# A change to a kernel

A Trainium2 kernel in raw Bass. Each change is traced through the code before it is run; then its result is given, and at the end why.

## The inputs

From the reference program:

~~~python
D_MODEL = 1024
BATCH = 1
SEQ = 512
DEPTH = 1
MEM_LEN = 256
MIX_WIDTH = D_MODEL
HGRN_WIDTH = MIX_WIDTH // 2
MLSTM_WIDTH = MIX_WIDTH - HGRN_WIDTH
HGRN_HEADS = 4
HGRN_HEAD_DIM = HGRN_WIDTH // HGRN_HEADS
MLSTM_HEADS = 4
MLSTM_HEAD_DIM = MLSTM_WIDTH // MLSTM_HEADS
CONV_WIDTH = 5
XATTN_HEADS = 4
XATTN_HEAD_DIM = D_MODEL // XATTN_HEADS
D_FF = 4 * D_MODEL
CHUNK = 64
NORM_EPS = 1e-6
MLSTM_FGATE_BIAS = 3.0
IN_SPLITS = (HGRN_WIDTH, HGRN_WIDTH, HGRN_WIDTH, HGRN_WIDTH, HGRN_WIDTH,
             MLSTM_WIDTH, MLSTM_WIDTH, MLSTM_WIDTH, MLSTM_WIDTH,
             MLSTM_HEADS, MLSTM_HEADS, MLSTM_HEADS, MLSTM_HEADS)
D_IN = 5 * HGRN_WIDTH + 4 * MLSTM_WIDTH + 4 * MLSTM_HEADS
ATT_HEADS = 8
ATT_KV_HEADS = 2
ATT_HEAD_DIM = 64
ATT_GROUP = ATT_HEADS // ATT_KV_HEADS
ATT_Q_DIM = ATT_HEADS * ATT_HEAD_DIM
ATT_KV_DIM = ATT_KV_HEADS * ATT_HEAD_DIM
WINDOW = 128
ATT_BLOCK = 128
ROPE_DIM = ATT_HEAD_DIM // 4
ROPE_THETA = 500000.0
GLA_HEADS = 4
EPS = 1e-6
def setup_inputs(seed=0):
    out = dict(first_inputs(seed))
    for name, value in second_inputs(seed + 1).items():
        if name != "x":
            out[name + "_2"] = value
    return out
def setup_inputs(seed=0):
    import zlib
    import numpy as np
    out = dict(_drawn_inputs(seed))
    spreads = {}
    factors = {'norm_xattn': 7.923,
     'norm_mem': 4.104,
     'mlstm_conv_b': 5.558,
     'attn_sink_2': 57.519,
     'norm_ple_2': 3.007}
    for name, (base, spread) in spreads.items():
        noise = np.random.default_rng([zlib.crc32(name.encode()), seed]).standard_normal(out[name].shape)
        drawn = base * np.exp(spread * noise) if base else spread * noise
        out[name] = __import__('jax').numpy.asarray(drawn.astype(out[name].dtype))
    for name, factor in factors.items():
        out[name] = (out[name] * factor).astype(out[name].dtype)
    return out
~~~

## The kernel

This version passes the check below. Parts that the changes do not touch are left out, as marked.

~~~python
from contextlib import ExitStack
from itertools import chain
import numpy as np
import concourse.bass as bass
from concourse import mybir
ALU = mybir.AluOpType
ACT = mybir.ActivationFunctionType
F32 = mybir.dt.float32
F32R = mybir.dt.float32r
I32 = mybir.dt.int32
AX = mybir.AxisListType
P = 128
S = 512
D = 1024
ST = S // P
KT = D // P
MEM = 256
MT_ = MEM // P
EPS = 1e-6
C = 128
CW = C + 1
H = 4
# ... lines 23 to 28 left out
XPANEL = 2048
# ... lines 30 to 67 left out
def build(nc, ctx, A, out):
# ... lines 69 to 75 left out
    arena = sb("arena", [P, ARENA])
# ... lines 77 to 100 left out
    small = sb("small", [P, 128])
    banks = [ctx.enter_context(nc.psum_tensor(f"bank{i}", [P, S], F32)) for i in range(8)]
    class Area:
        def __init__(self, at=0, of=None):
            self.at, self.of = at, arena if of is None else of
        def take(self, *dims):
            n = int(np.prod(dims))
            a = self.of[:, self.at:self.at + n]
            self.at += n
            assert self.at <= ARENA, self.at
            if len(dims) == 1:
                return a
            names = "abcdef"[:len(dims)]
            return a.rearrange(f"p ({' '.join(names)}) -> p {' '.join(names)}", **dict(zip(names, dims)))
# ... lines 115 to 119 left out
    def S_(name):
        if name not in sems:
            sems[name] = sem(name)
        return sems[name]
    def bank_claim(pe, n):
        if USE[n]:
            pe.wait_ge(bank_free[BANK[n]], USE[n])
        return banks[BANK[n]]
    def bank_ready(ins, n):
        ins.then_inc(bank_full[BANK[n]], 1)
    def bank_written(eng, n):
        eng.wait_ge(bank_full[BANK[n]], USE[n] + 1)
# ... lines 132 to 149 left out
    panels, parts = [], []
    PB = {}
    own_signals = split_count = 0
    part_used = sem("part_used")
    def add(w, c0, n, base, groups=4, k0=0, kt=KT, closes=True, split=True, count=4, opens=True):
# ... lines 155 to 157 left out
        first = len(parts)
# ... lines 159 to 167 left out
        panels.append(dict(parts=range(first, len(parts)), base=base, groups=groups, opens=opens))
    def stage(name, w, cols, base=None, **kw):
        PB[name] = len(panels)
# ... lines 171 to 226 left out
        before = p - 6 if p >= late + 6 else slot_user.get(p)
        if before is not None:
            part_done(eng, before)
    def part_done(eng, p):
        if parts[p]["bank"] is not None:
            bank_written(eng, parts[p]["bank"])
        else:
            eng.wait_ge(part_used, parts[p]["signal"])
# ... lines 235 to 247 left out
    for which in range(2):
        at = 0
        for name, _, _, count in COLUMNS[which]:
# ... lines 251 to 254 left out
        which, c = COL[name]
        return PT[:, which, c + i:c + i + 1]
    ss, ms, sd, rstd = small[:, 0:4], small[:, 4:8], small[:, 8:12], small[:, 12:16]
    gbias = PT[:, 1, P - 1:P]
    head_ss, head_r = rows[:, 2944:2976], rows[:, 2976:3008]
    sink = rows[:, 3008:3016]
    pos_f = rows[:, 3016:3020]
    sm_a, sm_b, sm_c, sm_d = (small[:, 32 + 16 * i:48 + 16 * i] for i in range(4))
# ... lines 263 to 265 left out
    a = Area()
    MIX = a.take(ST, D)
    GATE = a.take(ST, D)
    mixer_top = a.at
# ... lines 270 to 275 left out
    piece = [heads(a.take(H * C)) for _ in range(7)]
    GZ, FG, FT = (spare[:, XPANEL + S * i:XPANEL + S * i + S] for i in range(3))
    RA, RE, RM = GZ, FG, FT
    RNS = spare_r[:, XPANEL + 3 * S:XPANEL + 4 * S]
# ... lines 280 to 282 left out
    HKL = [heads(MIX[:, j, 512:1024]) for j in range(4)]
    HAT = [heads(GATE[:, j, 512:1024]) for j in range(2)]
    HKDT = [heads(GATE[:, 2 + j, 512:1024]) for j in range(2)]
    HQD = [heads(bc[:, 512 * i:512 * i + 512]) for i in range(2)]
    EG_ = [rows[:, 3044 + 4 * i:3048 + 4 * i] for i in range(2)] + [rows[:, 3060 + 4 * i:3064 + 4 * i] for i in range(2)]
    vm_at = mixer_top + 3 * H * S + 2 * H * ST * CW + ST * 512
    WG = Area(vm_at).take(KT, P)
    WGS = Area(vm_at + KT * P, arena_r).take(2, KT, P)
    CIN = X.rearrange("p j (a s) -> p (j a) s", s=S)
    b = Area(mixer_top)
    COUT = b.take(8, S)
    WT = b.take(2, ST, S)
    rows_at = b.at
    b.take(MT_, D)
# ... lines 297 to 299 left out
    b = Area(vm_at + ST * H * CW)
    NEAR = b.take(ST, 2, P)
    OFF = [b.take(3 * P) for _ in range(2)]
    b.take(2 * P)
    memx_at = b.at
# ... lines 305 to 311 stand in the diff
    var = small[:, 112:120].rearrange("p (w j) -> p w j", w=2)
    inv = small[:, 120:128].rearrange("p (w j) -> p w j", w=2)
    eps_ = small[:, 17:18]
    def first_act(act):
        act.wait_ge(S_("consts"), 1)
        act.activation(small[:, 19:20], eps_, ACT.Sqrt)
        for j in range(ST + 1):
            if j < ST:
                act.wait_ge(S_("x_in%d" % j), 16)
                act.activation(XS[:, j, :], X[:, j, :], ACT.Square, scale=1.0 / 32.0, accum_out=mean8[:, 0, 0, j:j + 1]).then_inc(S_("first_sq"), 1)
            if j:
                act.wait_ge(S_("first_sq"), j)
                act.activation(var[:, 0, j - 1:j], mean8[:, 0, 0, j - 1:j], ACT.Sqrt, bias=eps_).then_inc(S_("first_sd"), 1)
# ... lines 325 to 327 left out
    def first_dve(dve, link):
        for j in range(ST):
            dve.wait_ge(S_("first_sd"), j + 1)
            link(dve.reciprocal(inv[:, 0, j:j + 1], var[:, 0, j:j + 1]))
# ... lines 332 to 335 left out
    def first_pe(pe):
        pe.wait_ge(S_("ident"), 1)
        for j in range(ST):
            pe.wait_ge(S_("first_xs"), j + 1)
            for d in range(KT):
                bank = bank_claim(pe, BASE["norm_mix"] + d)
                ins = pe.transpose(bank[:, j * P:(j + 1) * P], XS[:, j, d * P:(d + 1) * P], ident[:, :])
                if j == ST - 1:
                    bank_ready(ins, BASE["norm_mix"] + d)
# ... lines 345 to 350 left out
    def router_act(act, added):
        act.activation(small[:, 19:20], eps_, ACT.Sqrt)
        for i in range(2):
            for j in range(ST):
                bank_done(act, added[i * ST + j])
                last = act.activation(half(XS, j, i), half(X, j, i), ACT.Square, scale=1.0 / 32.0, accum_out=mean8[:, 0, i, j:j + 1])
            if i:
                last.then_inc(S_("late_sq"), 1)
            for d in (4 * i, 4 * i + 2):
                bank = bank_take(act, BASE["norm_ffn"] + d)
                bank_release(act.activation(XTN[d], bank[:, :], ACT.Copy, scale=par("norm_ffn_2", d)), BASE["norm_ffn"] + d)
        late_root(act, 2)
        act.activation(small[:, 19:20], eps_, ACT.Exp)
    def scale_rows(act, j):
        for i in range(2):
            act.activation(eights(XS[:, j, :], i), in_order(half(X, j, i)), ACT.Copy, scale=inv[:, 0, j:j + 1]).then_inc(S_("rows_scaled"), 1)
# ... lines 367 to 396 left out
    def late_root(act, k):
        act.wait_ge(S_("late_ms"), k)
        act.activation(var[:, 0], var[:, 0], ACT.Sqrt, bias=eps_).then_inc(S_("late_sd"), 1)
# ... lines 400 to 419 left out
        bank = bank_take(dve, n)
        return dve.scalar_tensor_tensor(half(X, j, i), bank[:, :], inv[:, 0, j:j + 1], half(X, j, i), ALU.mult, ALU.add)
    def keep_busy(pe, n, count, cols=S):
        bank = bank_claim(pe, n)
        for _ in range(count):
# ... lines 425 to 435 left out
    def final_mix_act(act, added):
# ... lines 437 to 446 left out
        act.activation(var, var, ACT.Sqrt).then_inc(S_("fused_sd"), 1)
        act.wait_ge(S_("fused_r"), fth("n5"))
        for i in range(2):
            act.activation(half(XS, ST - 1, i), half(XS, ST - 1, i), ACT.Copy, scale=inv[:, 1, ST - 1:ST]).then_inc(S_("fused_xa"), 1)
        for d in range(KT):
            evac_hi(act, BASE["norm_mix2"] + d, XTS[:, 0, d, :], par("norm_mix_2", d))
    def final_mix_dve(dve, link, added):
# ... lines 454 to 462 left out
        dve.scalar_tensor_tensor(var[:, 1], var[:, 0], EPS, var[:, 1], ALU.mult, ALU.add).then_inc(S_("fused_ms"), 1)
        dve.wait_ge(S_("fused_sd"), fth("n5"))
        dve.reciprocal(inv, var).then_inc(S_("fused_r"), 1)
# ... lines 466 to 484 left out
    def product(pe, w, x, fm, toks=S, cn=512, ready=None):
        for _ in product_steps(pe, w, x, fm, toks, cn, ready):
            pass
    def product_steps(pe, w, x, fm, toks=S, cn=512, ready=None):
        panel = panels[w]
        for p in panel["parts"]:
            part = parts[p]
            if part["split"]:
                pe.wait_ge(S_("w_split"), part["split"])
                halves = [h.rearrange("p (k n) -> p k n", k=part["kp"]) for h in split_slot(p)]
                pairs = ((0, 0), (0, 1), (1, 0))
            else:
                pe.wait_ge(raw_full[p % 4], 16 * (p // 4 + 1))
                halves = [raw(p).rearrange("p (k n) -> p k n", k=part["kp"])]
                pairs = ((0, 0),)
            for kk in range(part["kp"] if ready is not None else 0):
                if isinstance(ready, Hidden):
                    pe.wait_ge(S_("ht_lo"), ready.first + part["k0"] + kk + 1)
                else:
                    bank_done(pe, ready[part["k0"] + kk])
            for g in range(panel["groups"]):
                n = panel["base"] + g
                opens = p == panel["parts"][0] and panel["opens"]
                bank = bank_claim(pe, n) if opens else banks[BANK[n]]
                for kk in range(part["kp"]):
                    k = part["k0"] + kk
                    for a, b in pairs:
                        if fm:
                            W_, x_ = halves[a][:, kk, g * P:(g + 1) * P], x[b][:, k, 0:toks]
                            dst = bank[:, 0:toks]
                        else:
                            j, c0 = g % ST, g // ST * 512
                            x_, W_ = halves[a][:, kk, c0:c0 + cn], x[b][:, k, j * P:(j + 1) * P]
                            dst = bank[:, 0:cn]
                        first = opens and kk == 0 and (a, b) == (0, 0)
                        final = part["bank"] is not None and kk == part["kp"] - 1 and (a, b) == pairs[-1]
                        ins = pe.matmul(dst, W_, x_, start=first, stop=final)
                if part["bank"] is not None:
                    bank_ready(ins, n)
                elif g == panel["groups"] - 1:
                    ins.then_inc(part_used, 1)
                yield
    def product_by_tile(pe, w, x):
        panel = panels[w]
        for j in range(ST):
            n = panel["base"] + j
            bank = bank_claim(pe, n)
            for p in panel["parts"]:
                part = parts[p]
# ... lines 534 to 540 left out
            bank_ready(ins, n)
# ... lines 542 to 544 left out
    def split_parts_of(pool, link, name, count=None, skip=0, takes_over=False):
        todo = [p for w in range(PB[name], next_stage(name)) for p in panels[w]["parts"] if parts[p]["split"]]
        if takes_over:
            pool.wait_ge(S_("w_split"), parts[todo[skip]]["split"] - 1)
        for p in todo[skip:None if count is None else skip + count]:
            pool.wait_ge(raw_full[p % 4], 16 * (p // 4 + 1))
            slot_free(pool, p)
            hi, lo = split_slot(p)
            link(pool.tensor_tensor(hi, raw(p), small[:, 18:19].to_broadcast([P, hi.shape[1]]), ALU.add))
            pool.tensor_tensor(lo, raw(p), hi.bitcast(F32), ALU.subtract).then_inc(S_("w_split"), 1)
            split_turn[0] += 1
    def split_hi(act, name, at, upto):
        todo = [p for w in range(PB[name], next_stage(name)) for p in panels[w]["parts"]]
        for p in todo[at[0]:upto]:
            act.wait_ge(raw_full[p % 4], 16 * (p // 4 + 1))
            slot_free(act, p)
            act.activation(split_slot(p)[0], raw(p), ACT.Copy).then_inc(S_("w_hi"), 1)
        at[0] = max(at[0], upto)
    def split_lo(pool, link, name, at, upto):
        todo = [p for w in range(PB[name], next_stage(name)) for p in panels[w]["parts"]]
        for p in todo[at[0]:upto]:
            hi, lo = split_slot(p)
            pool.wait_ge(S_("w_hi"), HI[p])
            pool.tensor_tensor(lo, raw(p), hi.bitcast(F32), ALU.subtract).then_inc(S_("w_split"), 1)
            split_turn[0] += 1
        at[0] = max(at[0], upto)
# ... lines 571 to 578 stand in the diff
            return w[:, :, k, :]
        return w[:, :, k // 4, (k % 4) * P:(k % 4 + 1) * P]
    def run_steps(steps, count):
        for _ in range(count):
            next(steps, None)
    def gates_product(pe, w, bank, n, count):
# ... lines 585 to 588 left out
        bank_ready(ins, n)
    turned = {"act": 0, "dve": 0}
    def evac_hi(act, n, dst, gain=1.0, toks=S):
        bank = bank_take(act, n)
        act.activation(dst, bank[:, 0:toks], ACT.Copy, scale=gain).then_inc(S_("x_hi"), 1)
        turned["act"] += 1
    def evac_lo(dve, n, dst, hi, gain=1.0, toks=S):
        turned["dve"] += 1
        dve.wait_ge(S_("x_hi"), turned["dve"])
        bank_release(dve.scalar_tensor_tensor(dst, banks[BANK[n]][:, 0:toks], gain, hi.bitcast(F32), ALU.mult, ALU.subtract), n)
# ... lines 599 to 627 left out
    hg_panels = PB["proj_m"]
# ... lines 629 to 694 left out
    def hg_act(act, link, hi):
        done = [0]
        def keys_of(m):
# ... lines 698 to 700 left out
            act.activation(HK, NLK[:, d, :, c * C:(c + 1) * C], ACT.Exp, scale=-1.0).then_inc(S_("h_k"), 1)
# ... lines 702 to 706 left out
        for m in range(2 * ST):
            d, i, c = chunk_of(m)
            cv = hg_view(CH, d, c)
            for l, b in enumerate(LEVELS):
# ... lines 711 to 713 left out
                act.activation(q, q, ACT.Exp, scale=1.0 if d == 0 else -1.0)
                k = hg_half(HKL[g % 4], b, d)
                act.activation(k, k, ACT.Exp, scale=-1.0 if d == 0 else 1.0).then_inc(S_("h_e"), 1)
                if l < 4:
                    hg_evacuate(act, done, hg_steps(m, l))
                    split_hi(act, "proj_m", hi, hg_parts(hg_steps(m, l)))
                if l == 2:
                    if m >= 2:
                        bank_written(act, hg_bank["out", m - 2, 0])
# ... lines 723 to 729 left out
                elif l == 4:
                    if i < ST - 1:
                        bank_written(act, hg_bank["keys", carried(m)[-1], 0] if carried(m) else BASE["gz"])
# ... lines 733 to 739 left out
                    split_hi(act, "proj_m", hi, hg_parts(hg_steps(m, l)))
            if i < ST - 1:
# ... lines 742 to 744 left out
                if used:
                    bank_written(act, hg_bank["state", used[-1], 0])
                bank_release(act.activation(HKDT[m % 2], bank[:, :].rearrange("p (h s) -> p h s", h=H), ACT.Copy), n)
        assert done[0] == 8
        act.wait_ge(S_("fg"), 1)
        link(act.activation(FT[0:64, :], FG[0:64, :], ACT.Abs))
        link(act.activation(FT[0:64, :], FT[0:64, :], ACT.Exp, scale=-1.0))
        act.activation(FT[0:64, :], FT[0:64, :], ACT.Ln, bias=1.0).then_inc(S_("ln_m"), 1)
        split_hi(act, "proj_m", hi, 14)
# ... lines 754 to 759 stand in the diff
            d, i, c = chunk_of(m)
            if m >= 2:
                pool.wait_ge(S_("h_kd"), len(carried(m - 1)))
            pool.tensor_tensor(HW[m % 2], hg_view(CH, d, c), NLK[:, d, :, c * C:(c + 1) * C],
                               ALU.add if d == 0 else ALU.subtract).then_inc(S_("h_w"), 1)
# ... lines 765 to 767 left out
        split_lo(pool, link, "proj_m", lo, 1)
        pool.wait_ge(S_("h_kl"), 1)
        for m in range(2 * ST):
            d, i, c = chunk_of(m)
            for l, b in enumerate(LEVELS):
                g = m * NL + l
                if g >= 4:
                    bank_written(pool, hg_bank["level", (g - 4) // NL, (g - 4) % NL])
                pool.tensor_tensor(hg_compact(g, b), hg_half(hg_view(CH, d, c), b, 1 - d), hg_ref(d, c, b), ALU.subtract)
                pool.tensor_tensor(hg_half(HKL[g % 4], b, d), hg_half(HW[m % 2], b, d), hg_ref(d, c, b), ALU.subtract).then_inc(S_("h_d"), 1)
                if 1 <= l <= 5:
                    split_lo(pool, link, "proj_m", lo, hg_parts(hg_steps(m, l - 1)))
                if l == 3 and m == 0:
                    bank_written(pool, BASE["gz"])
# ... lines 782 to 787 stand in the diff
        return fn(slice(32, 36), slice(None, None, -1))
    def hg_dve(dve, link):
        def query(m, l):
            d, i, c = chunk_of(m)
            g, b = m * NL + l, LEVELS[l]
# ... lines 793 to 815 left out
        def out(m):
# ... lines 817 to 819 left out
            o = MIX[:, c, 0:512]
# ... lines 821 to 839 left out
        bank = bank_take(dve, n)
# ... lines 841 to 866 left out
        for j in range(ST):
            n = BASE["proj_m"] + 8 + j
# ... lines 869 to 877 left out
    spread = lambda h, d: BASE["spread"] + 2 * h + d
    score = lambda h, s: BASE["mlstm"] + 2 * ST * h + s
    cell_out = lambda h, t: BASE["mlstm"] + 2 * ST * h + ST + t
    heads_of = lambda x, half: x.rearrange("p (c r) -> p c r", r=2 * H)[:, :, H * half:H * half + H]
    def off_cols(s, d):
# ... lines 883 to 888 stand in the diff
        turn_pe(pe, MEMX, MT_, BASE["norm_mem"])
        product(pe, PB["xk"], MEMTS, fm=True, toks=MEM, ready=range(BASE["norm_mem"], BASE["norm_mem"] + KT))
        pe.wait_ge(S_("rows"), 1)
        n = BASE["gates"]
        bank = bank_claim(pe, n)
        for i, r in enumerate((RA, RE)):
# ... lines 895 to 909 stand in the diff
                for _ in steps:
                    pass
            pe.wait_ge(S_("conv"), 4 * (h // 2 + 1))
            for s in range(ST):
                n = score(h, s)
                bank = bank_claim(pe, n)
                bank_ready(pe.matmul(bank[:, :], COUT[:, 4 + h, s * P:(s + 1) * P], COUT[:, h, :], start=True, stop=True), n)
                run_steps(steps, (0, 1, 0, 1)[s])
            if h + 1 < H:
                spread_rows(h + 1)
# ... lines 920 to 922 left out
            bank_done(pe, score(h, ST - 1))
            for t in range(ST):
                n = cell_out(h, t)
                bank = bank_claim(pe, n)
# ... lines 927 to 931 left out
                bank_ready(ins, n)
                run_steps(steps, t % 2)
        turned = [BASE["turn_a"] + d for d in range(4)] + [BASE["turn_b"] + d for d in range(4)]
        steps = product_steps(pe, PB["out1"], XB, fm=False, ready=turned)
        run_steps(steps, 6)
        for i in range(4):
            pe.wait_ge(S_("mix_b"), i + 1)
            mix_turn(pe, BASE["turn_b"] + i, 4 + i, 1)
            run_steps(steps, i < 2)
        for _ in steps:
            pass
    def mix_turn(pe, n0, d0, count=4):
        for i in range(count):
            bank = bank_claim(pe, n0 + i)
            for j in range(ST):
                ins = pe.transpose(bank[:, j * P:(j + 1) * P], MIX[:, j, (d0 + i) * P:(d0 + i + 1) * P], ident[:, :])
            bank_ready(ins, n0 + i)
    def conv_centre(act, part):
        for at, i in enumerate(CONV[part]):
            n = BASE["conv%d" % part] + at
            bank = bank_claim(act, n)
            bank_ready(act.activation(bank[:, :], CIN[:, i, :], ACT.Identity, scale=par("conv_w", 16 + i), bias=par("conv_b", i)), n)
    def conv_silu(act, part):
        for at, i in enumerate(CONV[part]):
            n = BASE["conv%d" % part] + at
            act.wait_ge(S_("conv_y"), 4 * part + at + 1)
            ins = act.activation(COUT[:, i, :], banks[BANK[n]][:, :], ACT.Silu)
            bank_release(ins, n)
        act.drain().then_inc(S_("conv"), 4)
    def conv_taps(dve, link, part, taps):
        for j in taps:
            lo, hi = max(0, 2 - j), min(S, S + 2 - j)
            for at, i in enumerate(CONV[part]):
                n = BASE["conv%d" % part] + at
                bank = bank_take(dve, n)
                last = dve.scalar_tensor_tensor(bank[:, lo:hi], CIN[:, i, lo + j - 2:hi + j - 2], par("conv_w", 8 * j + i), bank[:, lo:hi], ALU.mult, ALU.add)
            link(last)
        if taps[-1] == 4:
            dve.sem_inc(S_("conv_y"), 4)
    def head_squares(act, h):
        bank_done(act, cell_out(h, ST - 1))
        for c in range(ST):
            ins = act.activation(COUT[:, h, c * C:(c + 1) * C], MIX[:, c, 512 + h * C:512 + (h + 1) * C], ACT.Square,
                                 accum_out=head_ss[:, 2 * H * c + H + h:2 * H * c + H + h + 1])
        return ins
    def mix_act(act, link, hi):
        for i in range(8):
# ... lines 979 to 995 stand in the diff
        hi = [2]
        split_hi(act, "xk", hi, 3)
        conv_centre(act, 1)
        split_hi(act, "xk", hi, 4)
# ... lines 1000 to 1010 stand in the diff
        bank = bank_take(act, n)
        for i, dst in enumerate((ATM, ETM)):
# ... lines 1013 to 1027 stand in the diff
            act.activation(NEAR, NEAR, ACT.Exp)
            for s in range(ST):
                g = h * ST + s
                if g >= 2:
                    bank_done(act, score((g - 2) // ST, (g - 2) % ST))
                for d in range(2):
                    cols, part = off_cols(s, d)
                    if cols.stop > cols.start:
                        ins = act.activation(OFF[s % 2][:, part], banks[BANK[spread(h, d)]][:, cols], ACT.Exp, bias=ATM[:, s, 32 * d + h:32 * d + h + 1])
                ins.then_inc(S_("dexp"), 1)
                if s == 1 and h:
                    if h >= 2:
                        for k in range(MT_):
                            n = BASE["xv"] + 2 * (h - 2) + k
                            bank = bank_take(act, n)
# ... lines 1043 to 1048 stand in the diff
        for j in range(ST):
            bank_done(act, BASE["proj_m"] + 12 + j)
# ... lines 1051 to 1059 stand in the diff
        for k in range(4):
            n = BASE["xk%d" % i] + k
            bank = bank_take(act, n)
            bank_release(act.activation(XK[:, 4 * i + k, :], bank[:, 0:MEM], ACT.Copy), n)
    def mix_pool(pool, link):
        split_parts_of(pool, link, "xk", count=2)
        bank_done(pool, hg_bank["out", 2 * ST - 1, 0])
        link(pool.memset(sel[:, :, :], 0.0))
        link(pool.affine_select(out=sel[:, :, :], in_=sel[:, :, :], compare_op=ALU.not_equal, fill=1.0, base=0,
                                pattern=[[-32, 2], [-1, 4], [0, P]], channel_multiplier=1))
# ... lines 1070 to 1086 stand in the diff
            bank_release(dve.tensor_tensor(GATE[:, j, 512:1024], bank[:, :], bc[:, 1536:2048], ALU.add), n)
        for j in range(ST):
            gate_b(j)
        for d in range(KT):
            evac_lo(dve, BASE["norm_mem"] + d, MEMTS[1][:, d, :], MEMTS[0][:, d, :], par("norm_mem", d), MEM)
        link(dve.tensor_scalar(RNS[0:64, :], RM[0:64, :], -1.0, None, ALU.mult))
        dve.scalar_tensor_tensor(RNS[64:128, :], RM[0:64, :], -1.0, RNS[0:64, :].bitcast(F32), ALU.mult, ALU.subtract)
# ... lines 1094 to 1104 stand in the diff
            for d in range(2):
                bank_take(dve, spread(h, d))
            for s in range(ST):
                b = slice(s * P, (s + 1) * P)
                for d in range(2):
                    ins = dve.scalar_tensor_tensor(NEAR[:, s, d, :], banks[BANK[spread(h, d)]][:, b], ATM[:, s, 32 * d + h:32 * d + h + 1],
                                                   band[:, 2 * d, :], ALU.add, ALU.min)
            ins.then_inc(S_("near"), 1)
        def weigh(h, s):
            kb = bank_take(dve, score(h, s))
# ... lines 1115 to 1121 left out
            bank_release(ins, score(h, s))
        near(0)
        for h in range(H):
            if h:
                bank_written(dve, cell_out(h - 1, ST - 1))
            for s in range(ST):
                weigh(h, s)
            for d in range(2):
                dve.sem_inc(bank_free[BANK[spread(h, d)]], 1)
            if h + 1 < H:
                bank_done(dve, score(h, ST - 1))
# ... lines 1133 to 1136 left out
            for t in range(ST):
                n = cell_out(h, t)
                bank = bank_take(dve, n)
                den = bank[:, :].rearrange("p (d x) -> p d x", d=2)[:, :, C]
                link(dve.scalar_tensor_tensor(sm_a[:, 0:2], den, -1.0, ETM[:, t, h:h + 33:32], ALU.mult, ALU.max))
                link(dve.tensor_tensor(sm_a[:, 0:2], den, sm_a[:, 0:2], ALU.max))
                link(dve.reciprocal(sm_a[:, 0:2], sm_a[:, 0:2]))
# ... lines 1144 to 1157 stand in the diff
        for h in range(H):
            for c in range(ST):
                o = MIX[:, c, 512 + h * C:512 + (h + 1) * C]
                r = 2 * H * c + H + h
                ins = dve.scalar_tensor_tensor(o, o, head_r[:, r:r + 1], GATE[:, c, 512 + h * C:512 + (h + 1) * C], ALU.mult, ALU.mult)
            ins.then_inc(S_("mix_b"), 1)
        for d in range(4):
            evac_lo(dve, BASE["turn_b"] + d, XTS[:, 1, 4 + d, :], XTS[:, 0, 4 + d, :], mix_gain(4 + d))
    a = Area(ST * D)
    XQ = a.take(KT, S)
    XK = Area(memx_at).take(KT, MEM)
    XV = Area(rows_at).take(MT_, D)
    XPT = a.take(2, MT_, S)
    XPA = Area(0).take(H, ST, MEM)
    a = Area(ST * D)
    ht_at = a.at
    a.take(2 * 16 * S)
    HTS = Area(ht_at, arena_r).take(2, 16, S)
# ... lines 1176 to 1178 left out
    PTB = Area(0).take(2, 10, P)
    UPW = Area(0).take(2, S)
    ZR = Area(2 * S).take(ST, 3, 32)
    b = Area(2 * 10 * P)
# ... lines 1183 to 1189 left out
    GT = Area(0).take(H * ST, C)
    GO = Area(0).take(ST, D)
    a = Area(ST * D)
# ... lines 1193 to 1202 left out
    PRO = [a.take(ST, 384) for _ in range(3)] + [bc[:, 0:ST * 384].rearrange("p (n k) -> p n k", n=ST)]
    a = Area(sco_at)
# ... lines 1205 to 1300 left out
    def attn_pe(pe, steps):
        at = rope_steps
        for op, (what, h, x) in enumerate(att_order):
            nn = att_bank[what, h, x]
            bank = bank_claim(pe, nn)
            if what == "score":
                r = slice(64 * (h % 2), 64 * (h % 2) + 64)
                lo, hi = att_cols(x)
# ... lines 1309 to 1315 left out
            else:
# ... lines 1317 to 1319 left out
                for i, (n, kb) in enumerate(att_pairs):
                    first = i == 0 or att_pairs[i - 1][0] != n
# ... lines 1322 to 1330 left out
    def attn_act(act):
# ... lines 1332 to 1340 left out
        def powers(h):
# ... lines 1342 to 1344 left out
            for n in range(ST):
                act.activation(PRO[h % 4][:, n, :], SCO[:, h % 2, n, :], ACT.Exp, bias=att_cell(sm_b, h)[:, n:n + 1],
                               accum_out=att_cell(sm_c, h)[:, n:n + 1])
            act.activation(att_cell(sm_d, h), att_cell(sm_b, h), ACT.Exp, bias=sink[:, h:h + 1]).then_inc(S_("aexp"), 1)
# ... lines 1349 to 1362 left out
    def attn_dve(dve, link):
        dve.memset(SCO[:, :, 0, 0:P], NEG)
        link(dve.memset(SCO[:, :, ST - 1, 2 * P:3 * P], NEG))
        def masked(p, ns):
            for n in ns:
                lo, hi = att_cols(n)
# ... lines 1369 to 1466 left out
    def gla_act(act, link):
# ... lines 1468 to 1510 left out
        act.activation(head_ss[:, 0:16], head_ss[:, 0:16], ACT.Sqrt).then_inc(S_("gla_sd"), 1)
        act.activation(GR[0], GR[0], ACT.Silu).then_inc(S_("gr"), 1)
# ... lines 1513 to 1522 left out
    def gla_dve(dve, link):
# ... lines 1524 to 1568 left out
        dve.tensor_scalar(head_ss[:, 0:16], head_ss[:, 0:16], 1.0 / 256, EPS, ALU.mult, ALU.add).then_inc(S_("gla_ms"), 1)
# ... lines 1570 to 1635 left out
    def panels_used(eng, q):
        if slot_used.get(q) is not None:
            eng.wait_ge(S_("x_used"), slot_used[q])
        else:
            i, w, _ = x_units[q // 2]
# ... lines 1641 to 1712 left out
        bank = bank_claim(pe, n)
# ... lines 1714 to 1724 left out
        bank = bank_claim(pe, n)
# ... lines 1726 to 1759 left out
    def expert_act(act, i):
        for h in range(2):
            n = x_bank["g", i, h]
            bank = bank_take(act, n)
            act.activation(eights(HG, h), in_order(bank[:, :]), ACT.Silu).then_inc(S_("silu"), 1)
            act.wait_ge(S_("silu"), 2 * i + h + 1)
            act.sem_inc(bank_free[BANK[n]], 1)
# ... lines 1767 to 1771 left out
        for h in range(2):
            n = x_bank["y", i, h]
            bank = bank_take(act, n)
            act.activation(YPS[0][:, h * 512:(h + 1) * 512], bank[:, :], ACT.Copy, scale=AFS[i % 2]).then_inc(S_("yp_hi"), 1)
# ... lines 1776 to 1787 left out
        which, c0 = COL["norm_ffn_eights"]
# ... lines 1789 to 1798 left out
        bank = bank_take(dve, n)
        dve.tensor_reduce(AFS[i % 2], bank[:, :], AX.X, ALU.add)
        bank_release(dve.tensor_scalar(OHT[i % 2], bank[:, :], 0.0, None, ALU.is_gt), n)
    def expert_dve(dve, i):
        expert_choice(dve, i + 1)
        for h in range(2):
# ... lines 1805 to 1810 left out
            dve.sem_inc(bank_free[BANK[n]], 1)
# ... lines 1812 to 1820 left out
        bank = bank_claim(pe, ple[g])
# ... lines 1822 to 1825 left out
        bank = bank_take(act, ple[g])
        bank_release(act.activation(PS_[g], bank[:, :], ACT.Copy), ple[g])
    @block.gpsimd
    def _(pool):
        link = Chain(pool, "pool_own")
        def early(name):
            split_parts_of(pool, link, name, count=2)
        def rest(name, skip=2):
# ... lines 1834 to 1839 left out
        pool.memset(small[:, :], 0.0).then_inc(S_("zeroed"), 1)
# ... lines 1841 to 1865 left out
        for d in range(2):
            for l, b in enumerate(LEVELS):
                split_lo(pool, link, "proj_h", lo_at, 7 + NL * d + l)
                m = levels_m[:, d, l, :]
                lo, hi = (0, b - 1) if d == 0 else (b, 2 * b - 1)
# ... lines 1871 to 1885 left out
        pool.wait_ge(S_("w_split"), parts[panels[PB["proj_g"]]["parts"][3]]["split"])
# ... lines 1887 to 1903 left out
    def _(pe):
# ... lines 1905 to 1909 left out
        steps = chain(*(product_steps(pe, PB["proj_m"] + i, XB, fm=i < 2) for i in range(4)))
        hg_pe(pe, steps)
        mix_pe(pe, steps)
        steps = product_steps(pe, PB["out1"] + 1, XB, fm=False)
        run_steps(steps, 8)
        late_pe(pe, eight("out1"), BASE["norm_x"], 0)
        for _ in steps:
            pass
        steps = product_steps(pe, PB["xqkv"], XB, fm=True, ready=eight("norm_x"))
        run_steps(steps, 4)
        late_pe(pe, eight("out1"), BASE["norm_x"], 1)
        for _ in steps:
# ... lines 1922 to 1943 left out
        steps = product_steps(pe, PB["xout"] + 1, XB, fm=False)
        run_steps(steps, 8)
        late_pe(pe, eight("xout"), BASE["norm_mlp"], 0)
        for _ in steps:
# ... lines 1948 to 1963 left out
        steps = chain(*(product_steps(pe, PB["proj_g"] + i, XB, fm=i < 2) for i in range(4)))
# ... lines 1965 to 1975 left out
        bank = bank_claim(pe, n)
# ... lines 1977 to 1984 left out
        steps = chain(*(product_steps(pe, PB["gatt"] + i, XB, fm=True) for i in range(2)))
# ... lines 1986 to 1990 left out
        for _ in steps:
# ... lines 1992 to 1994 left out
        steps = chain(*(product_steps(pe, PB["proj_r"] + i, XB, fm=i < 2) for i in range(4)))
# ... lines 1996 to 1998 left out
        for _ in steps:
            pass
        steps = chain(*(product_steps(pe, PB["ygla"] + 2 * h + i, [GTS[:, b, 4 * h:4 * h + 4] for b in range(2)], fm=True, ready=eight("turn_gla")[4 * h:]) for h in range(2) for i in range(2)))
        run_steps(steps, 8)
        gla_turn(pe, 1)
        for _ in steps:
            pass
        product(pe, PB["out2"], XB, fm=False, ready=eight("ygla"))
        steps = product_steps(pe, PB["out2"] + 1, XB, fm=False)
        run_steps(steps, 6)
        router_turn(pe, out2, 0)
        for _ in steps:
# ... lines 2011 to 2014 left out
        bank = bank_claim(pe, n)
# ... lines 2016 to 2029 left out
        bank = bank_claim(pe, n)
# ... lines 2031 to 2040 left out
        bank = bank_claim(pe, n)
# ... lines 2042 to 2049 left out
        bank = bank_claim(pe, n)
# ... lines 2051 to 2056 left out
        bank = bank_claim(pe, n)
# ... lines 2058 to 2070 left out
        steps = product_steps(pe, PB["ple_gate"], XB, fm=False, ready=eight("norm_ple"))
        run_steps(steps, 4)
        late_pe(pe, last_scatter, BASE["norm_ple"], 1)
        for _ in steps:
            pass
        product_by_tile(pe, PB["ple_gate"] + 1, XB)
    @block.scalar
    def _(act):
        link = Chain(act, "act_own")
# ... lines 2080 to 2084 left out
        act.activation(CS_, ANG[:, 0], ACT.Sin, scale=0.5).then_inc(S_("sin"), 1)
# ... lines 2086 to 2089 left out
        for d in range(2):
# ... lines 2091 to 2099 left out
            act.activation(t, t, ACT.Ln, bias=1.0).then_inc(S_("ln_h"), 1)
# ... lines 2101 to 2116 left out
        def powers(h):
            for i in range(ST * h, ST * h + ST):
                n = BASE["xscore"] + i
                act.wait_ge(S_("xmax"), i + 1)
                bank_release(act.activation(XPA[:, i // ST, i % ST, :], banks[BANK[n]][:, 0:MEM], ACT.Exp, bias=sm_b[:, i:i + 1], scale=inv[:, 0, i % ST:i % ST + 1],
                                            accum_out=sm_c[:, i:i + 1]), n)
# ... lines 2123 to 2161 left out
        bank = bank_take(act, BASE["z"])
# ... lines 2163 to 2167 left out
        for d in range(2):
# ... lines 2169 to 2174 left out
            act.activation(GT, GT, ACT.Ln, bias=1.0).then_inc(S_("ln_g"), 1)
# ... lines 2176 to 2224 left out
        def end_root(count, j0, j1):
            act.wait_ge(S_("end_ms"), count)
            act.activation(var[:, 1, j0:j1], var[:, 1, j0:j1], ACT.Sqrt, bias=eps_).then_inc(S_("end_sd"), 1)
        def scale_half(count, j, i):
            act.wait_ge(S_("end_r"), count)
            act.activation(half(X, j, i), half(XS, j, i), ACT.Copy, scale=inv[:, 1, j:j + 1]).then_inc(S_("y_act"), 1)
# ... lines 2231 to 2253 left out
    def _(dve):
        link = Chain(dve, "dve_own")
        freq = (500000.0 ** (-np.arange(0, 16, 2, dtype=np.float32) / np.float32(16))).astype(np.float32)
        dve.wait_ge(S_("zeroed"), 2)
        dve.memset(eps_, EPS).then_inc(S_("consts"), 1)
# ... lines 2259 to 2273 left out
        dve.sem_inc(S_("ang"), 1)
# ... lines 2275 to 2292 left out
        dve.sem_inc(S_("cum_h"), 1)
# ... lines 2294 to 2314 left out
        def shares(h):
# ... lines 2316 to 2318 left out
            dve.tensor_tensor(XPA[:, h], XPA[:, h], sm_d[:, c].unsqueeze(2).to_broadcast([P, ST, MEM]), ALU.mult).then_inc(S_("xprob"), 1)
# ... lines 2320 to 2392 left out
        for d in range(2):
# ... lines 2394 to 2396 left out
            dve.sem_inc(S_("gt_used"), 1)
# ... lines 2398 to 2404 left out
        dve.sem_inc(S_("gt_used"), 1)
# ... lines 2406 to 2425 left out
        bank = bank_take(dve, n)
        bank_release(dve.tensor_copy(AFT, bank[:, :]), n)
        dve.wait_ge(S_("late_sd"), 2)
        dve.reciprocal(inv[:, 0], var[:, 0]).then_inc(S_("late_r"), 1)
# ... lines 2430 to 2440 left out
        bank = bank_take(dve, n)
# ... lines 2442 to 2446 left out
        dve.sem_inc(S_("picks"), 1)
        n = BASE["slotT"]
        bank = bank_take(dve, n)
        bank_release(dve.tensor_scalar(PICK, bank[:, 0:ST * NE].rearrange("p (j e) -> p j e", j=ST), 0.0, None, ALU.is_lt), n)
        bank_done(dve, n)
        dve.sem_inc(S_("picks"), 1)
        n = BASE["slots"]
        bank = bank_take(dve, n)
# ... lines 2455 to 2462 left out
        dve.reciprocal(inv[:, 0], var[:, 0]).then_inc(S_("late_r"), 1)
# ... lines 2464 to 2475 left out
        def end_inverse(count, j0, j1):
            dve.wait_ge(S_("end_sd"), count)
            dve.reciprocal(inv[:, 1, j0:j1], var[:, 1, j0:j1]).then_inc(S_("end_r"), 1)
# ... lines 2479 to 2499 left out
    def _(sp):
# ... lines 2501 to 2504 left out
        def load(p):
            if p >= 4:
                if parts[p - 4]["split"]:
                    sp.wait_ge(S_("w_split"), parts[p - 4]["split"])
# ... lines 2509 to 2525 left out
        for q in range(2 * 4 * 3 * PAIRS):
# ... lines 2527 to 2531 left out
            if q == 8:
                sp.wait_ge(S_("w_split"), parts[late - 1]["split"])
# ... lines 2534 to 2582 left out
    for which in range(2):
        at = 0
        for _, name, first, count in COLUMNS[which]:
# ... lines 2586 to 2612 left out
~~~

## The check

Each version is built for the chip and then run in the instruction-level simulator with its race detector on. The run must end, and the outputs must be finite and agree with the reference within bounds. A version can fail by a data race, a semaphore race, a deadlock, NaN or inf, wrong values, a read of memory that it has not written, or a refusal by the build. The simulator fills memory that was never written with NaN and refuses most reads of bytes that still belong to an earlier tile.

## Change 1, to the kernel above

~~~diff
--- before.py
+++ after.py
@@ -305,7 +305,7 @@
     MEMX = b.take(MT_, D)
     sel, sel_r = (x[:, 0:1024].rearrange("p (r x) -> p r x", x=P) for x in (bc, bc_r))
     SQM = Area(mixer_top + KT * S).take(MT_, D)
-    SQH = Area(mixer_top + KT * S + MT_ * D).take(4 * ST, C)
+    SQH = [Area(mixer_top + KT * S + MT_ * D + i * S).take(S) for i in range(3)]
     MEMTS = [shared_r[:, (2 * b + 1) * 2048:(2 * b + 2) * 2048].rearrange("p (k s) -> p k s", k=KT) for b in range(2)]
     XS = MIX
     mean8 = small[:, 96:112].rearrange("p (w i j) -> p w i j", w=2, i=2)
@@ -571,8 +571,8 @@
     def next_stage(name):
         return min([w for w in PB.values() if w > PB[name]] + [len(panels)])
     HI = {}
-    for name, first in (("proj_h", 2), ("proj_m", 0), ("xk", 2), ("ple_gate", 2)):
-        for p in [p for w in range(PB[name], next_stage(name)) for p in panels[w]["parts"]][first:]:
+    for name, first in (("proj_h", 2), ("proj_m", 0), ("xk", 2), ("xv", 0), ("ple_gate", 2)):
+        for p in [p for w in range(PB[name], next_stage(name)) for p in panels[w]["parts"]][first:1 if name == "xv" else None]:
             HI[p] = len(HI) + 1
     def padded(w, k):
         if len(w.shape) == 4 and w.shape[2] == KT:
@@ -754,6 +754,11 @@
         bank_written(act, hg_bank["level", 2 * ST - 1, NL - 1])
         act.dma_start(MEMX, A["mem"].rearrange("a (j p) d -> p (a j) d", p=P)).then_inc(S_("mem_in"), 16)
         split_hi(act, "proj_m", hi, 15)
+        act.wait_ge(S_("mem_in"), 16)
+        for j in range(MT_):
+            ins = act.activation(SQM[:, j, :], MEMX[:, j, :], ACT.Square, accum_out=ss[:, j:j + 1])
+        link(ins)
+        act.activation(sd[:, 0:MT_], ss[:, 0:MT_], ACT.Sqrt, scale=1.0 / D, bias=eps_).then_inc(S_("sd_part"), 1)
     def hg_pool(pool, link):
         lo = [0]
         def keys_sum(m):
@@ -782,6 +787,8 @@
                     pool.memset(VM[:, :, :, C:CW], 1.0)
                 if l == 3 and m + 1 < 2 * ST:
                     keys_sum(m + 1)
+        split_lo(pool, link, "proj_m", lo, 14)
+        pool.wait_ge(S_("gate_max"), 1)
         split_lo(pool, link, "proj_m", lo, 16)
     def both(fn):
         fn(slice(0, 4), slice(None))
@@ -883,6 +890,11 @@
         own = (ST - 1 - s) * P
         return (slice((s + 1) * P, S), slice(0, own)) if d == 0 else (slice(0, s * P), slice(own, own + s * P))
     def mix_pe(pe, steps):
+        def spread_rows(h):
+            for d in range(2):
+                n = spread(h, d)
+                bank = bank_claim(pe, n)
+                bank_ready(pe.matmul(bank[:, :], sel_r[:, d * H + h, :], RNS, start=True, stop=True), n)
         for _ in steps:
             pass
         pe.wait_ge(S_("mem_xs"), 1)
@@ -895,15 +907,13 @@
             for j in range(ST):
                 ins = pe.transpose(bank[:, i * 256 + j * 64:i * 256 + (j + 1) * 64], r[0:64, j * P:(j + 1) * P], ident[0:64, 0:64])
         bank_ready(ins, n)
-        product(pe, PB["xk"] + 1, MEMTS, fm=True, toks=MEM)
+        steps = product_steps(pe, PB["xk"] + 1, MEMTS, fm=True, toks=MEM)
+        run_steps(steps, 14)
+        pe.wait_ge(S_("sel_set"), 1)
+        spread_rows(0)
+        for _ in steps:
+            pass
         steps = chain(*(product_steps(pe, PB["xv"] + i, MEMTS, fm=False) for i in range(2)))
-        pe.wait_ge(S_("sel_set"), 1)
-        def spread_rows(h):
-            for d in range(2):
-                n = spread(h, d)
-                bank = bank_claim(pe, n)
-                bank_ready(pe.matmul(bank[:, :], sel_r[:, d * H + h, :], RNS, start=True, stop=True), n)
-        spread_rows(0)
         for h in range(H):
             run_steps(steps, 1)
             if h == H - 1:
@@ -979,17 +989,12 @@
             bank_done(act, BASE["proj_m"] + i)
         bank_done(act, hg_bank["out", 2 * ST - 1, 0])
         conv_centre(act, 0)
-        act.wait_ge(S_("mem_in"), 16)
-        for j in range(MT_):
-            ins = act.activation(SQM[:, j, :], MEMX[:, j, :], ACT.Square, accum_out=ss[:, j:j + 1])
-        ins.then_inc(S_("sq_part"), 1)
         split_hi(act, "proj_m", hi, 16)
-        act.wait_ge(S_("ms_part"), 1)
-        act.activation(sd[:, 0:MT_], ms[:, 0:MT_], ACT.Sqrt).then_inc(S_("sd_part"), 1)
         act.wait_ge(S_("r_a"), 1)
         for j in range(MT_):
             ins = act.activation(MEMX[:, j, :], MEMX[:, j, :], ACT.Copy, scale=rstd[:, j:j + 1])
         ins.then_inc(S_("mem_xs"), 1)
+        act.activation(small[:, 19:20], eps_, ACT.Silu)
         conv_silu(act, 0)
         for d in range(KT):
             evac_hi(act, BASE["norm_mem"] + d, MEMTS[0][:, d, :], par("norm_mem", d), MEM)
@@ -1000,11 +1005,12 @@
         act.wait_ge(S_("mt"), 1)
         act.activation(RE[0:64, :], RE[0:64, :], ACT.Exp, scale=-1.0).then_inc(S_("rows"), 1)
         split_hi(act, "xk", hi, 5)
-        def scan_squares(c):
+        def scan_squares(c, to):
             for h in range(H):
-                ins = act.activation(SQH[:, H * c + h, :], MIX[:, c, h * C:(h + 1) * C], ACT.Square, accum_out=head_ss[:, 2 * H * c + h:2 * H * c + h + 1])
+                ins = act.activation(to[:, h * C:(h + 1) * C], MIX[:, c, h * C:(h + 1) * C], ACT.Square, accum_out=head_ss[:, 2 * H * c + h:2 * H * c + h + 1])
             return ins
-        scan_squares(0)
+        scan_squares(0, SQH[0])
+        scan_squares(1, SQH[1])
         keys_evacuate(act, 0)
         split_hi(act, "xk", hi, 6)
         n = BASE["gates"]
@@ -1013,15 +1019,12 @@
             ins = act.activation(dst[:, :, :], bank[:, 256 * i:256 * i + 256].rearrange("p (j r) -> p j r", j=ST), ACT.Copy)
         bank_release(ins, n)
         act.drain().then_inc(S_("cols"), 1)
-        scan_squares(1)
         split_hi(act, "xk", hi, 7)
-        scan_squares(2)
-        scan_squares(3).then_inc(S_("sq_part"), 1)
+        scan_squares(2, SQH[2])
         split_hi(act, "xk", hi, 8)
-        act.wait_ge(S_("ms_part"), 2)
-        act.activation(heads_of(head_ss, 0), heads_of(head_ss, 0), ACT.Sqrt).then_inc(S_("sd_part"), 1)
         conv_silu(act, 1)
         act.dma_start(X[:, :, :], A["x"].rearrange("a (j p) d -> p (a j) d", p=P)).then_inc(S_("x_again"), 16)
+        split_hi(act, "xv", [0], 1)
         keys_evacuate(act, 1)
         for h in range(H):
             act.wait_ge(S_("near"), h + 1)
@@ -1043,6 +1046,11 @@
                             bank_release(act.activation(XV[:, k, (h - 2) * 512:(h - 1) * 512], bank[:, :], ACT.Copy), n)
                     if h < 3:
                         head_squares(act, h - 1)
+            if h == 0:
+                bank_written(act, score(0, ST - 1))
+                link(scan_squares(3, COUT[:, H, :]))
+            if h == 1:
+                act.activation(heads_of(head_ss, 0), heads_of(head_ss, 0), ACT.Sqrt, scale=1.0 / P, bias=eps_).then_inc(S_("sd_part"), 1)
         head_squares(act, 2)
         for d in range(4):
             evac_hi(act, BASE["turn_a"] + d, XTS[:, 0, d, :], mix_gain(d))
@@ -1051,9 +1059,8 @@
             ins = act.activation(GATE[:, j, 512:1024], GATE[:, j, 512:1024], ACT.Sigmoid)
         ins.then_inc(S_("gate_b"), 1)
         act.activation(small[:, 19:20], eps_, ACT.Sqrt)
-        head_squares(act, 3).then_inc(S_("sq_part"), 1)
-        act.wait_ge(S_("ms_part"), 3)
-        act.activation(heads_of(head_ss, 1), heads_of(head_ss, 1), ACT.Sqrt).then_inc(S_("sd_part"), 1)
+        link(head_squares(act, 3))
+        act.activation(heads_of(head_ss, 1), heads_of(head_ss, 1), ACT.Sqrt, scale=1.0 / P, bias=eps_).then_inc(S_("sd_part"), 1)
         for d in range(4):
             evac_hi(act, BASE["turn_b"] + d, XTS[:, 0, 4 + d, :], mix_gain(4 + d))
     def keys_evacuate(act, i):
@@ -1070,17 +1077,15 @@
         pool.affine_select(out=sel_r[:, :, :], in_=sel[:, :, :], compare_op=ALU.not_equal, fill=1.0, base=-64,
                            pattern=[[-32, 2], [-1, 4], [0, P]], channel_multiplier=1).then_inc(S_("sel_set"), 1)
         split_lo(pool, link, "xk", [2], 8)
-        split_parts_of(pool, link, "xv")
+        split_lo(pool, link, "xv", [0], 1)
+        split_parts_of(pool, link, "xv", skip=1)
     def mix_dve(dve, link):
         link(dve.tensor_tensor(RA[0:64, :], GZ[0:64, :], FG[0:64, :], ALU.subtract))
         link(both(lambda p, r: dve.tensor_tensor_scan(RM[p, r], RA[p, r], RA[p, r], 0.0, ALU.max, ALU.max)))
-        conv_taps(dve, link, 0, (0, 1))
-        dve.wait_ge(S_("sq_part"), 1)
-        dve.tensor_scalar(ms[:, 0:MT_], ss[:, 0:MT_], 1.0 / D, EPS, ALU.mult, ALU.add).then_inc(S_("ms_part"), 1)
-        conv_taps(dve, link, 0, (3,))
+        dve.sem_inc(S_("gate_max"), 1)
         dve.wait_ge(S_("sd_part"), 1)
         dve.reciprocal(rstd[:, 0:MT_], sd[:, 0:MT_]).then_inc(S_("r_a"), 1)
-        conv_taps(dve, link, 0, (4,))
+        conv_taps(dve, link, 0, (0, 1, 3, 4))
         def gate_b(j):
             n = BASE["proj_m"] + 12 + j
             bank = bank_take(dve, n)
@@ -1094,11 +1099,6 @@
         link(dve.tensor_tensor(RE[0:64, :], FG[0:64, :], RM[0:64, :], ALU.add))
         dve.sem_inc(S_("mt"), 1)
         conv_taps(dve, link, 1, (0, 1, 3, 4))
-        dve.wait_ge(S_("sq_part"), 2)
-        dve.tensor_scalar(heads_of(head_ss, 0), heads_of(head_ss, 0), 1.0 / P, EPS, ALU.mult, ALU.add).then_inc(S_("ms_part"), 1)
-        link(dve.tensor_tensor(MIX[:, :, 0:512], MIX[:, :, 0:512], GATE[:, :, 0:512], ALU.mult))
-        dve.wait_ge(S_("sd_part"), 2)
-        link(dve.reciprocal(heads_of(head_r, 0), heads_of(head_ss, 0)))
         scan_half = MIX[:, :, 0:512].rearrange("p c (h x) -> p c h x", h=H)
         dve.wait_ge(S_("cols"), 1)
         def near(h):
@@ -1144,14 +1144,18 @@
                 o = MIX[:, t, 512 + h * P:512 + (h + 1) * P]
                 link(dve.tensor_scalar(o, bank[:, 0:C], sm_a[:, 0:1], None, ALU.mult))
                 release_own(dve, dve.scalar_tensor_tensor(o, bank[:, 256:256 + C], sm_a[:, 1:2], o, ALU.mult, ALU.add), n)
+                if h == 0:
+                    ins = dve.tensor_tensor(MIX[:, t, 0:512], MIX[:, t, 0:512], GATE[:, t, 0:512], ALU.mult)
                 if h == 1:
                     ins = dve.tensor_tensor(scan_half[:, t], scan_half[:, t], heads_of(head_r, 0)[:, t].unsqueeze(2).to_broadcast([P, H, C]), ALU.mult)
+            if h == 0:
+                link(ins)
+                dve.wait_ge(S_("sd_part"), 2)
+                link(dve.reciprocal(heads_of(head_r, 0), heads_of(head_ss, 0)))
             if h == 1:
                 ins.then_inc(S_("mix_a"), 1)
         for d in range(2, 4):
             evac_lo(dve, BASE["turn_a"] + d, XTS[:, 1, d, :], XTS[:, 0, d, :], mix_gain(d))
-        dve.wait_ge(S_("sq_part"), 3)
-        dve.tensor_scalar(heads_of(head_ss, 1), heads_of(head_ss, 1), 1.0 / P, EPS, ALU.mult, ALU.add).then_inc(S_("ms_part"), 1)
         dve.wait_ge(S_("sd_part"), 3)
         link(dve.reciprocal(heads_of(head_r, 1), heads_of(head_ss, 1)))
         dve.wait_ge(S_("gate_b"), 1)
~~~

### Trace

1. Hunks in order.
- `SQH`: one 2048-column view becomes three 512-column views.
- `HI`: adds part 0 of `xv`.
- `hg_act`: gains the `MEMX` squares, a link, and the Sqrt with `sd_part`.
- `hg_pool`: stops at part 14, waits `gate_max`, then goes to 16.
- `mix_pe`: `spread_rows(0)` moves to after 14 steps of `xk`+1.
- `mix_act`: loses the `sq_part`/`ms_part` exchange and gains a Silu table touch. Scans 0, 1 and 2 go to `SQH`, and scan 3 goes to `COUT[:, H, :]` inside the head loop. The Sqrt for half 0 moves to h == 1, and `xv` part 0 gets `split_hi`.
- `mix_pool`: `split_lo` for `xv` part 0, then the rest with skip=1.
- `mix_dve`: `gate_max` increment, no `ms_part`, merged taps, and the `MIX*GATE` product moves into the h == 0 tile loop.

2. Space. The old `SQH` was 16·128 = 2048 columns and the new one is 3·512 = 1536 from the same start, so it stays inside the old extent. `SQM` keeps its address, 8192+4096 = 12288 to 14336.

3. Is `SQM` written while scan data there is still read? ScalarE now writes it after `bank_written(act, hg_bank["level", 2 * ST - 1, NL - 1])`, where the old code also waited for the last `out` bank. The lines naming the tenants of columns 12288 to 14336 (270 to 275) are left out. The printed readers of `NLK` (`keys_of` and the `HW` add) precede the last level. No fault can be shown from the printed lines.

4. Statistics. `link(ins)` separates the accumulator writes from the Sqrt that reads `ss`. This matters because the Trainium skill's VectorE page reports a ScalarE accumulator output read stale by the next operation when no semaphore stands between. sqrt(ss/D + eps) equals the old two-step value. `sd_part` rises once in `hg_act`, once at h == 1 and once at the end, and the waits are 1, 2 and 3. The values agree.

5. Can `gate_max` hang? Pool holds parts 14 and 15 until VectorE passes its `RM` scan in `mix_dve`. VectorE before that drains `proj_m` + 8 + j, which needs parts up to 11, and pool has split up to 14. `proj_m` + 12 + j is taken in `gate_b`, after the increment. ScalarE's part 15 `split_hi` follows the last `out`, as before. `hg_steps` is left out; nothing printed asks for part 14 before the last output. No cycle is visible.

6. `HI` numbering. `w_hi` increments follow xk 2..7, then xv 0, then ple_gate, the same order as the dictionary. `split_hi(act, "xv", [0], 1)` handles `todo[0:1]`, `split_lo` waits `HI[p]`, and `skip=1` starts at part 1. Each part is split once, and the low half inherits raw data and slot ownership through `w_hi`. The chain closes.

7. `spread_rows(0)` after 14 of 16 steps. Four parts times four groups make 16 steps, so steps 13 and 14 complete groups 0 and 1 of the last part. `sel_set` is awaited first, and `rows` was awaited earlier, which covers `RNS`. The bank map is left out. A bank owned by `conv1` is released by `conv_silu(act, 1)`, before which only parts up to xk 8 are asked. A bank of groups 0 or 1 can be released by `keys_evacuate` in order. A bank of groups 2 or 3 would hang, but no printed line places it there.

8. Scan 3's destination. `COUT[:, 4, :]` is read by `score(0, s)` as the stationary operand. ScalarE waits `bank_written(act, score(0, ST - 1))`, and heads 1 to 3 read rows 5 to 7. The overwrite is ordered after its readers.

9. Scans against the gating product. The old VectorE code waited `sq_part` 2, raised by `scan_squares(3)`, before `MIX[:, :, 0:512] * GATE`. That wait is gone. For chunks 0, 1 and 2, ScalarE issues the squares before its first `dexp`. `weigh(0, s)` consumes those exponentials, so the tile loop comes after them. Those three chunks close.

10. Chunk 3: what orders ScalarE's read of `MIX[:, 3, 0:512]` before VectorE's write at h = 0, t = 3? ScalarE on h = 0 waits `near` 1, issues OFF for s = 0..3, raises `dexp` to 4, waits for `score(0, 3)` to be written, and only then issues four Squares. `link` counts on ScalarE's own chain. VectorE finishes `weigh(0, 3)` with `dexp` at 4, already raised before the Squares. It increments `bank_free` for spread, waits for its own release of `score(0, 3)`, and runs `near(1)`, which waits only for TensorE's spread banks. Then t = 0, 1, 2, 3 each take `cell_out(0, t)`, and t = 3 writes `MIX[:, 3, 0:512]`.

11. Could TensorE carry the order indirectly? Its `cell_out(0, t)` follows `bank_done(pe, score(0, ST - 1))`, released by VectorE in `weigh`. ScalarE's printed bank releases near there, `keys_evacuate(act, 1)` and earlier, come before scan 3. Its next ones, the `XV` evacuations, need h ≥ 2. `xv` part 0's `w_hi` also precedes scan 3. Lines 920 to 922, 927 to 931 and 1133 to 1136 are left out, but no printed signal is raised by scan 3 that they could await.

12. Does `sd_part` 2 cover it? VectorE waits for it after `link(ins)`, when all four products are issued. ScalarE raises it at h == 1, after scan 3. It therefore protects the reciprocal, not the write. `near` 2 orders VectorE before ScalarE, the opposite direction. The read and the write of chunk 3 stay unordered. In time the Squares may well finish first, since the VectorE path has `near(1)` and three tiles between, so the values could come out right while the conflict remains.

13. Remaining places. The moved `conv_taps` still take banks from `conv_centre(act, 0)`, issued before ScalarE waits `r_a`. The half-1 Sqrt follows `link(head_squares(act, 3))`. Both hold.

14. Weighing. The bank and slot questions in steps 5 and 7 rest on unseen maps and show no fault. The missing order between `scan_squares(3, COUT[:, H, :])` and the t = 3 gating product is visible in the printed lines and appears on every schedule. The forecast is that the race detector reports ScalarE's read of `MIX[:, 3, 0:512]` against VectorE's write.

Verdict before the run: it fails with a data race (chance of passing: 23 in 100).

### Result

The version failed with a data race.

~~~text
RaceCondition: Single-core race (core 0)
WRITE(arena) without proper synchronization with prior op READ(arena) which is Activation instruction #315, but this WRITE is only synchronized with Activation instructions through #314.
Prior Instruction I-11146 : ACT Activation wait:S[bank_full3]>=31 out=[dt.float32@arena_set+10240:[[26752, 128], [1, 128]], dt.float32@rows_set+2968:[[5120, 128], [1, 1]]] in=[dt.float32@arena_set+3072:[[26752, 128], [1, 128]], 0, 1, 0] func=ActivationFunctionType.Square 
Current Instruction I-13027 : DVE TensorTensor wait:S[bank_free3]>=33 out=[dt.float32@arena_set+3072:[[26752, 128], [1, 512]]] in=[dt.float32@arena_set+3072:[[26752, 128], [1, 512]], dt.float32@arena_set+7168:[[26752, 128], [1, 512]]] op=AluOpType.mult  update:S[dve_own]++1
~~~

## Trying a fix

Steps 10 and 12 found this. Activation #315 is scan 3's head 0: 3072 is `MIX` row 3, 2968 is `head_ss` column 24. I-13027 is the t = 3 product. `sd_part` 2 also comes too late: ScalarE first needs `weigh(1, 0)`, behind that wait, so move both ends.

~~~diff
--- before.py
+++ after.py
@@ -1050,5 +1050,4 @@
                 bank_written(act, score(0, ST - 1))
                 link(scan_squares(3, COUT[:, H, :]))
-            if h == 1:
                 act.activation(heads_of(head_ss, 0), heads_of(head_ss, 0), ACT.Sqrt, scale=1.0 / P, bias=eps_).then_inc(S_("sd_part"), 1)
         head_squares(act, 2)
@@ -1135,4 +1134,7 @@
                 for d in range(2):
                     evac_lo(dve, BASE["turn_a"] + d, XTS[:, 1, d, :], XTS[:, 0, d, :], mix_gain(d))
+            if h == 0:
+                dve.wait_ge(S_("sd_part"), 2)
+                link(dve.reciprocal(heads_of(head_r, 0), heads_of(head_ss, 0)))
             for t in range(ST):
                 n = cell_out(h, t)
@@ -1151,6 +1153,4 @@
             if h == 0:
                 link(ins)
-                dve.wait_ge(S_("sd_part"), 2)
-                link(dve.reciprocal(heads_of(head_r, 0), heads_of(head_ss, 0)))
             if h == 1:
                 ins.then_inc(S_("mix_a"), 1)
~~~

`sd_part` 2 now follows all four scans and precedes every gating product, so chunk 3 is ordered. ScalarE raises it at the end of h = 0, needing only `near` 1, the score banks and `weigh(0, 0)` and `weigh(0, 1)`, so the hidden cycle over `weigh(1, 0)` is gone too. The counts stay 1, 2, 3 and no space is added. The remaining risk is a later fault in unseen bank or weight-slot maps that the first stop concealed. Chance of passing: 80 in 100.

The patched version passed the check.

The run confirms that with the wait and the Sqrt moved together no race or deadlock is left in the simulator; the patched version was not run on a chip. It tested both moves at once, so neither is proven alone, and the cycle itself never ran. The patch cures the fault but orders more than needed: only the t = 3 product needs scan 3, yet all four h = 0 tiles now wait for it and for the Sqrt. It gives up that overlap and the Sqrt's place at h == 1.

## Why change 1 failed

A wait orders every later read and write of the waiting engine after the work that the signal covers. Before the change, `sq_part` 2, raised by `scan_squares(3)`, stood ahead of the gating product; the diff removed it, and `link` on ScalarE orders nothing for VectorE.

The second fault is a cycle (not run). A wait can be met only if its producer needs nothing that the waiting engine does later. ScalarE raised `sd_part` 2 after its h = 1 loop, where g = 6 does `bank_done` on `score(1, 0)`.

On a chip the engines are ordered only by semaphores, so the race is real, though timing probably hides it; the cycle would hang there.

The trace in hindsight. Steps 9, 10 and 12 decided it, and what they say of the missing order holds. Step 4 counted `sd_part` waits 1, 2, 3 correctly but never asked whether raise 2 could be reached, and step 12 placed that wait without following ScalarE's g = 6. Its remark that the values could come out right overlooked that the run would then not end. So the likely deadlock went unnoticed; the patched version does not have it. Steps 3, 5 and 7 rested on left-out lines; the patched version keeps those edits, which settles them for the simulator. Step 9 relied on `weigh` waiting for `dexp`, in lines left out.

To carry over. When a wait is removed or moved, or its producer moves, list every read and write on the waiting engine that the old wait also protected, and find what orders each of them now. Then check that each remaining wait can be met before the waiting engine does the work that the producer itself needs.
